# A change to a kernel

A Trainium2 kernel in raw Bass. Each change is traced through the code before it is run; then its result is given, and at the end why.

## The inputs

From the reference program:

~~~python
D_MODEL = 1024
BATCH = 1
SEQ = 256
DEPTH = 2
MEM_LEN = 256
EPS = 1e-6
RW_HEAD = 64
RW_HEADS = D_MODEL // RW_HEAD
RW_DECAY_LORA = 64
RW_AAA_LORA = 64
RW_MV_LORA = 32
RW_GN_EPS = 64e-5
GDN_HEAD = 128
GDN_HEADS = D_MODEL // GDN_HEAD
GDN_CONV = 4
GDN_CHUNK = 64
MLA_HEADS = 8
MLA_HEAD = D_MODEL // MLA_HEADS
MLA_Q_RANK = 256
MLA_KV_RANK = 256
IDX_HEADS = 8
IDX_HEAD = 64
TOPK_MAX = 256
Q_BLOCK = 128
XA_HEADS = 4
XA_HEAD = D_MODEL // XA_HEADS
D_FF = 2816
N_EXPERTS = 8
TOP_K = 2
D_FF_EXPERT = 3584
N_DENSE = (DEPTH + 1) // 2
N_MOE = DEPTH // 2
A_SPLITS = (D_MODEL, D_MODEL, D_MODEL, RW_DECAY_LORA, RW_AAA_LORA)
B_SPLITS = (3 * D_MODEL, GDN_HEADS, GDN_HEADS)
C_SPLITS = (MLA_Q_RANK, MLA_KV_RANK, IDX_HEAD, IDX_HEADS)
A_IN = sum(A_SPLITS)
B_IN = sum(B_SPLITS)
C_IN = sum(C_SPLITS)
G_IN = 3 * D_MODEL
D_IN = A_IN + B_IN + C_IN + G_IN
kernel_name = 'hybrid_rwkv7_gdn_dsa_moe_block'
~~~

The reference program's inputs, by name, type and shape:

~~~text
x: float32 [1, 256, 1024]
mem: float32 [1, 256, 1024]
norm_mix: float32 [2, 1024]
w_in: float32 [2, 1024, 9944]
rw_mu: float32 [2, 3200]
rw_w0: float32 [2, 1024]
rw_w2: float32 [2, 64, 1024]
rw_a0: float32 [2, 1024]
rw_a2: float32 [2, 64, 1024]
rw_k_k: float32 [2, 1024]
rw_k_a: float32 [2, 1024]
rw_r_k: float32 [2, 16, 64]
rw_gn_g: float32 [2, 1024]
rw_gn_b: float32 [2, 1024]
rw_v0: float32 [1, 1024]
rw_v1: float32 [1, 1024, 32]
rw_v2: float32 [1, 32, 1024]
gdn_conv: float32 [2, 4, 3072]
gdn_A_log: float32 [2, 8]
gdn_dt_bias: float32 [2, 8]
gdn_norm_g: float32 [2, 128]
mla_q_norm: float32 [2, 256]
mla_w_uq: float32 [2, 256, 1024]
mla_kv_norm: float32 [2, 256]
mla_w_uk: float32 [2, 256, 8, 128]
mla_w_uv: float32 [2, 256, 8, 128]
idx_w_q: float32 [2, 256, 512]
idx_k_g: float32 [2, 64]
idx_k_b: float32 [2, 64]
w_mix_out: float32 [2, 1024, 1024]
mem_norm: float32 [1024]
norm_xattn: float32 [2, 1024]
xa_w_q: float32 [2, 1024, 1024]
xa_w_kv: float32 [2, 1024, 2048]
xa_w_o: float32 [2, 1024, 1024]
norm_ffn: float32 [2, 1024]
ffn_w_gate: float32 [1, 1024, 2816]
ffn_w_up: float32 [1, 1024, 2816]
ffn_w_down: float32 [1, 2816, 1024]
moe_router: float32 [1, 1024, 8]
moe_w_gate: float32 [1, 8, 1024, 3584]
moe_w_up: float32 [1, 8, 1024, 3584]
moe_w_down: float32 [1, 8, 3584, 1024]
final_norm: float32 [1024]
~~~

## The kernel

This version passes the check below. Parts that the changes do not touch are left out, as marked.

~~~python
import math
from contextlib import ExitStack
import numpy as np
import concourse.bass as bass
from concourse import mybir
F32 = mybir.dt.float32
ALU = mybir.AluOpType
ACT = mybir.ActivationFunctionType
AX = mybir.AxisListType
P = 128
D = 1024
T = 256
# ... lines 13 to 44 left out
CONSTS = [("ident", 128), ("ones", 128), ("blk", 128), ("maskbd", 128), ("antibd", 128),
          ("maskGA", 128), ("maskGB", 128), ("gdnmask", 256), ("level", 128 * LEVELS),
# ... lines 47 to 51 left out
def make_consts():
# ... lines 53 to 57 left out
    c = {
        "ident": s == t, "ones": np.ones((P, P)), "blk": same, "maskbd": same, "antibd": ~same,
        "maskGA": np.where(t < 64, strict, incl), "maskGB": np.where(t < 64, incl, strict),
        "gdnmask": np.concatenate([np.where(s < t, -1.0, 0.0), np.where(s <= t, 1.0, 0.0)], 1),
        "level": np.concatenate([(s // (2 * b) == t // (2 * b)) & ((s // b) % 2 == 1) & ((t // b) % 2 == 0)
# ... lines 63 to 67 left out
    c["fill"] = np.concatenate([np.where(k <= q + P * a, 0.0, FILL) for a in range(TT)], 1)
    return np.concatenate([np.asarray(c[n], np.float32).reshape(P, w) for n, w in CONSTS], 1)
SEMS = ("in_dma par_dma mem_dma out_dma slot0 slot1 slot2 weights_used mixers_done "
# ... lines 71 to 77 stand in the diff
        "ml_sq ml_ss ml_ms ml_sd ml_n kI_m kI_v kI_var kI_ms kI_sd kI_n ix_full ix_rl ix_free "
        "at_L at_max at_exp at_p at_T at_PT at_O at_Of mix_full "
        "fslot0 fslot1 fslot2 fslot3 fslot4 fslot5 w_hi w_lo wb_used f_hi act_f gu_full silu act_t down_full rt_full rt_l rt_d rt_e").split()
class Counter:
# ... lines 82 to 85 left out
    def inc(self, name):
        self.sent[name] = self.sent.get(name, 0) + 1
        self.latest = name
        return self.sems[name], 1
    def last(self):
        return self.sems[self.latest], self._at(self.latest, self.sent[self.latest])
    def need(self, name, k=1, spare=0, view=None):
        n = self.seen[name, view] = self.seen.get((name, view), 0) + k
        return self._at(name, n - spare) if n > spare else None
    def skip(self, name, k, view=None):
        self.seen[name, view] = self.seen.get((name, view), 0) + k
# ... lines 97 to 105 left out
def build(nc, x, mem, consts, params, w_in, w2, a2, v1, v2, w_uq, w_uk, w_uv, w_qI, w_mix, xa_q, xa_kv, xa_o,
          ff_g, ff_u, ff_d, router, me_g, me_u, me_d, final_norm, out, stop=None):
    ctx = ExitStack()
    with ctx:
        def sb(name, shape):
            return ctx.enter_context(nc.sbuf_tensor(name, shape, F32))
        S = {n: ctx.enter_context(nc.semaphore(n)) for n in SEMS}
# ... lines 113 to 119 left out
        ring = sb("ring", [P, MIX_SLOTS * SLOT])
        gates = sb("gates", [P, TT, NE])
        rout = sb("rout", [P, KT, NE])
# ... lines 123 to 129 stand in the diff
        def view(buf, start, *shape):
            v = buf[:, start:start + math.prod(shape)]
            names = "abcd"[:len(shape)]
            if len(shape) > 1:
                v = v.rearrange(f"p ({' '.join(names)}) -> p {' '.join(names)}", **dict(zip(names, shape)))
            return v
        def area(*shape):
            nonlocal at
            v = view(arena, at, *shape)
            at += math.prod(shape)
            assert at <= MIXF
            return v
        yflat = yacc[:, :, :].rearrange("p a b -> p (a b)")
        xn = view(arena, NORM_AT, TT, D)
        sqj = view(arena, NORM_AT + TT * D, D)
        rkv = area(24, T)
        branch = rkv[:, 0:KT, :]
        BASE = at
        raw = area(4, 260)
        gate = area(4, T)
        at = BASE
# ... lines 151 to 160 stand in the diff
        gbt = area(TT, 16)
        ke, qe = area(4, T), area(4, T)
        kq = area(TT, 2, P)
# ... lines 164 to 171 stand in the diff
        qI = area(4, T)
        rl = area(4, T)
        at = BASE + 1040 + 1024
        cqk = area(4, T)
        kI = area(T)
        wI = area(TT, 8)
        mt = area(6, T)
        vt = area(TT, D)
        score, negm = area(TT, T), area(TT, T)
        m8 = area(8)
        Lm, Pr, PT = area(2, 2 * T), area(2, 2 * T), area(2, 2 * T)
        amax, asum, ainv = area(2, 2), area(2, 2), area(2, 2)
        at = 0
        def parts(*shape):
            a = area(math.prod(shape)).bitcast(mybir.dt.bfloat16)
            return [view(a, i * math.prod(shape), *shape) for i in range(2)]
        w_parts = [parts(FFN_SLOT) for _ in range(FFN_BUFS)]
# ... lines 189 to 192 left out
        def C(name, a=0, b=None):
            lo, w = CCOL[name]
            return cs[:, lo + a:lo + (w if b is None else b)]
        def pc(l, name, j=0):
            return par[:, l, PCOL[name] + j:PCOL[name] + j + 1]
        def b4(ap, n=4):
            return ap.unsqueeze(1).to_broadcast([ap.shape[0], n, ap.shape[1]])
        def bk(i, lo=0, w=512):
            return bank[i][:, lo:lo + w]
        def bk4(i):
            return bank[i][:, :].rearrange("p (a b) -> p a b", a=4)
# ... lines 204 to 257 left out
        def _(sp):
# ... lines 259 to 274 left out
            def load_ffn(chunks, done=0):
                for ch in chunks:
# ... lines 277 to 282 left out
                    for _, shape, src, _, _ in ch:
                        sp.dma_start(view(ring, (n % FFN_BUFS) * FFN_SLOT, *shape), src
# ... lines 285 to 308 left out
        def _(pe):
# ... lines 310 to 313 left out
            def tr(o, i_):
                return tr_(o, i_, C("ident")[0:i_.shape[0], 0:i_.shape[0]])
# ... lines 316 to 319 left out
            def chunk(slots, ndma=1):
                s, _ = pe_s.next(slots)
# ... lines 322 to 341 left out
            def proj_chunks(n, src):
                for _ in range(n):
# ... lines 344 to 356 left out
            def norm():
                pe.wait_ge(S["norm_xn"], c.need("norm_xn", 2))
                for b in range(4):
                    for k in (2 * b, 2 * b + 1):
                        for t in range(TT):
                            m = tr(bk(4 + b, (k % 2) * 256 + t * P, P), xn[:, t, k * P:(k + 1) * P])
                            if not k and not t:
                                release(m)
# ... lines 365 to 385 stand in the diff
                proj(w[:, 0:1024].rearrange("p (k n) -> p k n", k=KT), 1, feat)
                wl = w[:, 1024:2048]
# ... lines 388 to 400 left out
                for j in range(RW_PAIRS):
                    jj = j % 4
# ... lines 403 to 407 left out
                    release(mm(bk(4, 0, T), C("blk"), tmp[:, 5, :], start=True, stop=True))
                    pe.wait_ge(S["rw_bon"], c.need("rw_bon"))
                    mm(bk(4, T, T), C("blk"), tmp[:, 7, :], start=True, stop=True).then_inc(S["rw_sums"], 1)
                    pe.wait_ge(S["rw_fm"], c.need("rw_fm"))
                    pe.wait_ge(S["rw_vv"], c.need("rw_vv"))
                    for q in range(4):
                        tr(bk(5, q * P, P), BK[:, q, :])
                    for q in range(4):
                        m = tr(bk(6, q * P, P), VV[:, q, :])
                        if q == 3:
                            m.then_inc(S["rw_tr"], 1)
                    for q in range(4):
                        mm(bk(7, q * P, P), BK[0:64, q, :], ZR[0:64, jj, q, :], start=True, stop=True)
                    for q in range(4):
                        m = mm(bk(2, q * P, P), BK[64:128, q, :], ZR[64:128, jj, q, :], start=True, stop=True)
                        if q == 3:
# ... lines 424 to 430 stand in the diff
                    mm(bk(5), C("blk"), branch[:, 2 * i:2 * i + 2, :], start=True, stop=True).then_inc(S["gn_m"], 1)
                    pe.wait_ge(S["gn_sq"], c.need("gn_sq"))
                    mm(bk(6), C("blk"), tmp[:, 0:2, :], start=True, stop=True).then_inc(S["gn_v"], 1)
                    pe.wait_ge(S["gn_y"], c.need("gn_y"))
                proj_chunks(2, feat)
            def recur_rw():
                def outputs(b, rhs, q, sig):
                    for jj in range(4):
                        o = bk(b, jj * P, P)
                        if q:
                            mm(o, ZR[:, jj, q, :], Sst[:, jj, :], start=True, stop=False)
                        mm(o[:, 0:64], GA[:, jj, q, :], rhs[:, jj, 0:64], start=not q, stop=not q)
                        m = mm(o[:, 64:128], GB[:, jj, q, :], rhs[:, jj, 64:128], start=not q, stop=True)
                        if jj == 3:
                            m.then_inc(S[sig], 1)
                for q in range(RW_CHUNKS):
                    if q:
                        pe.wait_ge(S["rc_Sn"], c.need("rc_Sn"))
                    outputs(6, Vad[:, :, q, :], q, "rc_P1")
                    pe.wait_ge(S["rc_R"], c.need("rc_R"))
                    for jj in range(4):
                        m = mm(bk(7, jj * P, P), XT[:, jj, q, :], Rbd[:, jj, :], start=True, stop=True)
                        if jj == 3:
                            m.then_inc(S["rc_U"], 1)
                    pe.wait_ge(S["rc_UV"], c.need("rc_UV"))
                    if q < RW_CHUNKS - 1:
                        for jj in range(4):
                            m = mm(bk(3, jj * P, P), BKt[:, jj, q, :], UV[:, jj, :], start=True, stop=True)
                            if jj == 3:
                                m.then_inc(S["rc_S"], 1)
                    outputs(2, UV, q, "rc_P2")
                    pe.wait_ge(S["rc_O"], c.need("rc_O"))
                    due = c.need("rc_Of", 1, spare=1)
                    if due is not None:
                        pe.wait_ge(S["rc_Of"], due)
                    for jj in range(4):
                        m = tr(bk(4, jj * P, P), Oad[:, jj, :])
                        if jj == 3:
                            m.then_inc(S["rc_OT"], 1)
                pe.wait_ge(S["rc_Of"], c.need("rc_Of", 0))
            def gdn(l):
# ... lines 472 to 480 left out
                for t in range(TT):
                    release(tr(bk(4, 16 * t, 8), g8[0:8, t * P:(t + 1) * P]))
                    m = tr(bk(4, 16 * t + 8, 8), b8[0:8, t * P:(t + 1) * P])
# ... lines 484 to 486 left out
                for h in range(GH):
                    hh = h % 4
                    sel = C("sel", P * h, P * h + P)[0:8]
# ... lines 490 to 492 left out
                    mm(bk(2), C("ones"), gt[:, 0:2, :], start=True, stop=True).then_inc(S["gd_ss"], 1)
# ... lines 494 to 498 left out
                    tr(bk(6, 0, P), gt[:, 3, 0:P])
                    for t in range(TT):
                        m = tr(bk(6, (1 + t) * P, P), rkv[:, 16 + h, t * P:(t + 1) * P])
                        if t:
# ... lines 503 to 512 stand in the diff
                    mm(bk(2), C("ones"), gt[:, 0:2, :], start=True, stop=True).then_inc(S["gt_ss"], 1)
                pe.wait_ge(S["gn_y"], c.need("gn_y"))
                proj_chunks(2, feat)
            def recur_gd():
                for t in range(TT):
# ... lines 518 to 524 left out
                    for i in range(4):
                        m = mm(bk(6, i * P, P), gXT[:, i, t, :], gR[:, i, :], start=True, stop=True)
# ... lines 527 to 529 left out
                    if t == 0:
                        for i in range(4):
                            m = mm(bk(7, i * P, P), ktm[:, i, :], gV[:, i, :], start=True, stop=True)
                            if i == 3:
                                m.then_inc(S["gr_S"], 1)
                    for i in range(4):
# ... lines 536 to 538 left out
                        m = mm(o, gV[:, i, :], gAT[:, i, t, :], start=not t, stop=True)
# ... lines 540 to 542 left out
            def attention(heads, kt):
# ... lines 544 to 552 left out
                for h in range(heads):
# ... lines 554 to 556 left out
                    for s in range(TT):
                        for qt in range(TT):
                            m = tr(bk(4 + h % 2, 256 * s + P * qt, P), Pr[:, h % 2, qt * 256 + s * P:qt * 256 + (s + 1) * P])
# ... lines 560 to 572 left out
            def mla(l):
# ... lines 574 to 584 left out
                for i in range(4):
                    m = mm(bk(2, 256 * (i // 2), T), C("ones"), mt[:, i, :], start=i % 2 == 0, stop=i % 2 == 1)
# ... lines 587 to 590 left out
                mm(bk(3, 0, T), C("blk"), kI, start=True, stop=True).then_inc(S["kI_m"], 1)
                pe.wait_ge(S["kI_v"], c.need("kI_v"))
                mm(bk(3, T, T), C("blk"), mt[:, 4, :], start=True, stop=True).then_inc(S["kI_var"], 1)
# ... lines 594 to 638 left out
            def weights_of(*shape):
# ... lines 640 to 642 left out
                return [view(w_parts[b][i], 0, *shape) for i in range(2)]
            def ffn(steps):
                for f in range(steps):
                    wg = weights_of(KT, 2 * P)
                    wu = weights_of(KT, 2 * P)
                    for j in range(2):
                        b = ngu[0] % 4
                        ngu[0] += 1
                        due = c.need("act_t", 1, spare=4, view="bank")
                        if due is not None:
                            pe.wait_ge(S["act_t"], due)
                        for col, w in ((0, wg), (T, wu)):
                            for n, (wi, xi) in enumerate(PASSES):
# ... lines 656 to 665 left out
                    for j in range(2):
                        pe.wait_ge(S["act_t"], c.need("act_t"))
                        for t in range(TT):
                            for h in range(2):
                                for n, (wi, xi) in enumerate(PASSES):
# ... lines 671 to 719 left out
        def _(act):
            c = Counter(S)
            sc = nc.scalar
            def norm(src, gain, l, dst):
# ... lines 724 to 731 left out
                for k in range(KT):
# ... lines 733 to 735 left out
                    sc.activation(dst[:, k, :], bk(4 + k // 2, (k % 2) * 256, T), ACT.Copy, scale=pc(l, gain, k)).then_inc(*c.inc("feat_ready"))
            nproj = [0]
            def evac(dst, f=ACT.Copy, **kw):
                n = nproj[0] % 2
                nproj[0] += 1
                act.wait_ge(S["proj_full"], c.need("proj_full"))
# ... lines 742 to 747 stand in the diff
                    if due is not None:
                        act.wait_ge(S["gate_free"], due)
                    evac(gate[:, j % 4, :], ACT.Sigmoid)
            def rwkv(l):
# ... lines 752 to 757 left out
                if l == 0:
                    act.wait_ge(*c.last())
                    sc.activation(vfirst[:, :, :], rkv[:, 16:24, :], ACT.Copy).then_inc(*c.inc("act_step"))
                act.wait_ge(*c.last())
                sc.activation(lora[0:64, :], lora[0:64, :], ACT.Tanh).then_inc(*c.inc("rkv_ready"))
                if l:
                    act.wait_ge(S["vlow_full"], c.need("vlow_full"))
                    act.wait_ge(*c.last())
                    sc.activation(vlo[0:32, :], bk(2, 0, T)[0:32], ACT.Copy).then_inc(*c.inc("vlow"))
# ... lines 767 to 773 left out
                for j in range(RW_PAIRS):
# ... lines 775 to 777 left out
                    sc.activation(VV[0:64, :, 64:128], rkv[0:64, 16 + j, :].rearrange("p (a b) -> p a b", a=4), ACT.Copy).then_inc(*c.inc("act_step"))
                    act.wait_ge(*c.last())
                    sc.activation(VV[64:128, :, 0:64], rkv[64:128, 16 + j, :].rearrange("p (a b) -> p a b", a=4), ACT.Copy).then_inc(*c.inc("rw_vv"))
# ... lines 781 to 795 left out
                    act.wait_ge(S["rw_tr"], c.need("rw_tr"))
                    act.wait_ge(*c.last())
# ... lines 798 to 803 stand in the diff
                            for lo in (0, 64):
                                act.wait_ge(*c.last())
                                sc.activation(branch[lo:lo + 64, j - 3:j + 1, 64 * q:64 * q + 64], bk4(4)[lo:lo + 64, :, 64 - lo:128 - lo], ACT.Copy).then_inc(*c.inc("rc_Of" if lo else "act_step"))
# ... lines 807 to 811 left out
            def gdn(l):
# ... lines 813 to 838 left out
                for h in range(GH):
                    hh = h % 4
# ... lines 841 to 852 left out
                    act.wait_ge(*c.last())
                    sc.activation(ktm[:, hh, :], bk(6, 0, P), ACT.Copy, scale=small[:, 32 + h:33 + h]).then_inc(*c.inc("act_step"))
# ... lines 855 to 860 stand in the diff
                            sc.activation(branch[:, h - 3:h + 1, t * P:(t + 1) * P], bk4(3 + t), ACT.Copy).then_inc(*c.inc("gr_Of"))
                for i in range(4):
# ... lines 863 to 866 left out
            def attention(heads, kt, masked):
                for h in range(heads):
# ... lines 869 to 875 left out
                    sc.activation(PT[:, h % 2, :], bk(4 + h % 2), ACT.Copy).then_inc(*c.inc("at_PT"))
                    for d in range(kt):
# ... lines 878 to 880 left out
                        sc.activation(branch[:, j, :], bk(6 + j % 2, 0, T), ACT.Copy).then_inc(*c.inc("at_Of"))
# ... lines 882 to 922 left out
            def high_part():
# ... lines 924 to 930 left out
                sc.activation(w_parts[b][0], ring[:, b * FFN_SLOT:(b + 1) * FFN_SLOT], ACT.Copy).then_inc(*c.inc("w_hi"))
# ... lines 932 to 943 left out
            sc.activation(small[0:1, 78:79], par[0:1, 0, 0:1], ACT.Copy).then_inc(*c.inc("act_step"))
            act.wait_ge(S["mem_dma"], 16)
            norm(yflat.rearrange("p (a b) -> p a b", a=TT), "mem_norm", 0, memf)
            act.wait_ge(S["in_dma"], 16)
            for l in range(LAYERS):
# ... lines 949 to 968 left out
                sc.activation(feat_parts[0], feat[:, :, :], ACT.Copy).then_inc(*c.inc("f_hi"))
                for _ in range(3):
# ... lines 971 to 986 left out
        def _(dve):
            c = Counter(S)
            v = nc.vector
            def norm(src, final=False):
                dve.wait_ge(S["norm_ss"], c.need("norm_ss", 2))
                v.tensor_scalar(small[:, 2:4], small[:, 0:2], 1.0 / D, EPS, ALU.mult, ALU.add).then_inc(*c.inc("norm_ms"))
# ... lines 993 to 996 left out
                for t in range(TT):
                    if final:
                        if t == 0:
                            dve.wait_ge(S["par_dma"], 64)
                        v.scalar_tensor_tensor(yflat[:, t * D:(t + 1) * D], src[:, t, :], small[:, 6 + t:7 + t],
# ... lines 1002 to 1010 left out
            def gated(first, last):
                for j in range(KT):
# ... lines 1013 to 1016 left out
                    else:
                        v.tensor_tensor(branch[:, j, :], gate[:, j % 4, :], branch[:, j, :], ALU.mult).then_inc(*c.inc("gate_free"))
# ... lines 1019 to 1039 stand in the diff
                pad_raw()
                for n in range(25):
                    dst = rkv[:, n, :] if n < 24 else lora
                    dve.wait_ge(S["proj_evac"], c.need("proj_evac"))
                    v.tensor_tensor(dst, raw[:, n % 4, 2:258], raw[:, n % 4, 3:259], ALU.subtract).then_inc(*c.inc("dve_step"))
# ... lines 1045 to 1051 stand in the diff
                        d = tmp[:, 2 + j % 2, :]
                        v.tensor_tensor(d, vfirst[:, j, :], rkv[:, 16 + j, :], ALU.subtract).then_inc(*c.inc("dve_step"))
                        dve.wait_ge(*c.last())
                        dve.wait_ge(S["vres_sig"], c.need("vres_sig"))
                        v.tensor_tensor(d, d, tmp[:, j % 2, :], ALU.mult).then_inc(*c.inc("dve_step"))
                        dve.wait_ge(*c.last())
                        v.tensor_tensor(rkv[:, 16 + j, :], rkv[:, 16 + j, :], d, ALU.add).then_inc(*c.inc("vres_done"))
                        dve.wait_ge(*c.last())
                for lo in (0, 64):
                    v.memset(VV[lo:lo + 64, :, lo:lo + 64], 0.0).then_inc(*c.inc("dve_step"))
                    dve.wait_ge(*c.last())
                for j in range(RW_PAIRS):
                    jj = j % 4
# ... lines 1065 to 1067 left out
                    for q in range(4):
                        s = slice(64 * q, 64 * q + 64)
                        v.tensor_tensor_scan(tmp[:, 1, s], C("ones")[:, 0:64], tmp[:, 0, s], 0.0, ALU.mult, ALU.add).then_inc(*c.inc("dve_step"))
# ... lines 1071 to 1077 left out
                    v.tensor_scalar(t_(12), t_(8), -1.0, pc(l, "k_a", j), ALU.add, ALU.mult).then_inc(*c.inc("dve_step"))
                    dve.wait_ge(*c.last())
                    v.scalar_tensor_tensor(t_(10), t_(12), 1.0, k_, ALU.add, ALU.mult).then_inc(*c.inc("dve_step"))
# ... lines 1081 to 1084 left out
                    v.tensor_scalar(t_(11), bk(4, 0, T), EPS, None, ALU.add).then_inc(*c.inc("rw_nrm"))
                    dve.wait_ge(*c.last())
                    v.tensor_tensor(k_, bk(4, T, T), v_, ALU.mult).then_inc(*c.inc("dve_step"))
# ... lines 1088 to 1091 left out
                    v.tensor_tensor(t_(9), t_(9), t_(11), ALU.mult).then_inc(*c.inc("dve_step"))
                    dve.wait_ge(*c.last())
                    v.tensor_tensor(t_(12), t_(9), t_(8), ALU.mult).then_inc(*c.inc("dve_step"))
                    dve.wait_ge(*c.last())
                    dve.wait_ge(S["rw_exp"], c.need("rw_exp"))
                    for lo in (0, 64):
# ... lines 1098 to 1100 left out
                        v.scalar_tensor_tensor(ZR[p_, jj, :, za], f(9), -1.0, f(4), ALU.mult, ALU.mult).then_inc(*c.inc("dve_step"))
                        dve.wait_ge(*c.last())
                        v.tensor_tensor(ZR[p_, jj, :, zb], r4(rkv[p_, j, :]), f(3), ALU.mult).then_inc(*c.inc("dve_step"))
                        dve.wait_ge(*c.last())
                        v.tensor_tensor(BK[p_, :, za], f(12), f(6), ALU.mult).then_inc(*c.inc("dve_step"))
                        dve.wait_ge(*c.last())
                        v.tensor_tensor(BK[p_, :, zb], f(10), f(6), ALU.mult).then_inc(*c.inc("dve_step"))
                        dve.wait_ge(*c.last())
                    v.tensor_copy(wc[:, jj, :], tmp[:, 3, 63:T:64]).then_inc(*c.inc("rw_fm"))
                    dve.wait_ge(*c.last())
                    dve.wait_ge(S["rw_G"], c.need("rw_G"))
                    v.tensor_tensor(GA[:, jj], bk4(7), b4(C("maskGA")), ALU.mult).then_inc(*c.inc("dve_step"))
# ... lines 1113 to 1123 stand in the diff
                    o = branch[:, 2 * i:2 * i + 2, :]
                    b2 = lambda n: bank[n][:, :].rearrange("p (a b) -> p a b", a=2)
                    dve.wait_ge(S["gn_m"], c.need("gn_m"))
                    v.scalar_tensor_tensor(o, b2(5), -1.0 / 64, o, ALU.mult, ALU.add).then_inc(*c.inc("dve_step"))
# ... lines 1128 to 1131 left out
                    v.tensor_scalar(tmp[:, 2:4, :], b2(6), 1.0 / 64, GN_EPS, ALU.mult, ALU.add).then_inc(*c.inc("gn_var"))
# ... lines 1133 to 1136 left out
                    v.tensor_tensor(o, o, tmp[:, 6:8, :], ALU.mult).then_inc(*c.inc("dve_step"))
                    dve.wait_ge(*c.last())
                    for j in (2 * i, 2 * i + 1):
                        v.tensor_scalar(branch[:, j, :], branch[:, j, :], pc(l, "gn_g", j), pc(l, "gn_b", j), ALU.mult, ALU.add).then_inc(*c.inc("dve_step"))
                        dve.wait_ge(*c.last())
                    v.tensor_tensor(o, o, rkv[:, 8 + 2 * i:10 + 2 * i, :], ALU.add).then_inc(*c.inc("gn_y"))
                    dve.wait_ge(*c.last())
                gated(True, False)
            def recur_rw(j):
                for q in range(RW_CHUNKS):
                    dve.wait_ge(S["rc_P1"], c.need("rc_P1"))
                    v.tensor_tensor(Rbd, bk4(6), b4(C("maskbd")), ALU.mult).then_inc(*c.inc("rc_R"))
                    dve.wait_ge(*c.last())
                    dve.wait_ge(S["rc_U"], c.need("rc_U"))
                    v.tensor_tensor(UV, bk4(7), Vad[:, :, q, :], ALU.add).then_inc(*c.inc("rc_UV"))
                    dve.wait_ge(*c.last())
                    more = q < RW_CHUNKS - 1
                    if more:
                        dve.wait_ge(S["rc_S"], c.need("rc_S"))
                        if q:
                            v.tensor_tensor(Stmp, bk4(3), Sst, ALU.add).then_inc(*c.inc("dve_step"))
                            dve.wait_ge(*c.last())
                    dve.wait_ge(S["rc_P2"], c.need("rc_P2"))
                    v.tensor_tensor(Oad, bk4(2), b4(C("antibd")), ALU.mult).then_inc(*c.inc("rc_O"))
                    dve.wait_ge(*c.last())
                    if more:
                        for jj in range(4):
                            v.scalar_tensor_tensor(Sst[:, jj, :], Stmp[:, jj, :] if q else bk(3, jj * P, P),
                                                     wc[:, jj, q:q + 1], C("maskbd"), ALU.mult, ALU.mult).then_inc(*c.inc("rc_Sn" if jj == 3 else "dve_step"))
                            dve.wait_ge(*c.last())
            def gdn(l):
                pad_raw()
                for n in range(24):
# ... lines 1170 to 1173 left out
                    for i in range(1, 4):
                        v.scalar_tensor_tensor(dst, raw[:, n % 4, i:i + 256], pc(l, "conv", 24 * i + n), dst,
                                                 ALU.mult, ALU.add).then_inc(*c.inc("raw_free" if i == 3 else "dve_step"))
# ... lines 1177 to 1179 left out
                v.tensor_tensor(ab[0:8, 2, :], ab[0:8, 2, :], ab[0:8, 3, :], ALU.add).then_inc(*c.inc("dve_step"))
                dve.wait_ge(*c.last())
                v.tensor_scalar(ab[0:8, 2, :], ab[0:8, 2, :], small[0:8, 8:9], -1.0, ALU.mult, ALU.mult).then_inc(*c.inc("dve_step"))
                dve.wait_ge(*c.last())
                for t in range(TT):
                    s = slice(t * P, t * P + P)
                    v.tensor_tensor_scan(g8[0:8, s], C("ones")[0:8, :], ab[0:8, 2, s], 0.0, ALU.mult, ALU.add).then_inc(*c.inc("gd_g" if t else "dve_step"))
                    dve.wait_ge(*c.last())
                dve.wait_ge(S["gd_gT"], c.need("gd_gT"))
                v.tensor_copy(gbt, bk(4, 0, 32).rearrange("p (a b) -> p a b", a=2)).then_inc(*c.inc("dve_step"))
                dve.wait_ge(*c.last())
                t2 = lambda ap: ap.rearrange("p (a b) -> p a b", a=2)
                for h in range(GH):
                    hh = h % 4
                    q_, k_ = rkv[:, h, :], rkv[:, 8 + h, :]
                    v.tensor_tensor(gt[:, 0, :], q_, q_, ALU.mult).then_inc(*c.inc("dve_step"))
# ... lines 1196 to 1199 left out
                    v.tensor_scalar(gt[:, 4:6, :], t2(bk(2)), EPS, None, ALU.add).then_inc(*c.inc("gd_nrm"))
# ... lines 1201 to 1203 left out
                        v.tensor_scalar(dec[:, t, :], bk(3, t * P, P), gbt[:, t, h:h + 1], 0.0, ALU.subtract, ALU.min).then_inc(*c.inc("dve_step"))
                        dve.wait_ge(*c.last())
                    v.tensor_scalar(small[:, 24 + h:25 + h], gbt[:, 0, h:h + 1], -1.0, bk(3, P - 1, 1), ALU.mult, ALU.add).then_inc(*c.inc("gd_dif"))
# ... lines 1207 to 1210 left out
                    v.tensor_tensor(gt[:, 3, :], k_, gt[:, 7, :], ALU.mult).then_inc(*c.inc("dve_step"))
                    dve.wait_ge(*c.last())
                    v.scalar_tensor_tensor(kq[:, :, 1, :], t2(q_), P ** -0.5, t2(gt[:, 6, :]), ALU.mult, ALU.mult).then_inc(*c.inc("dve_step"))
                    dve.wait_ge(*c.last())
                    v.tensor_tensor(kq[:, :, 0, :], t2(gt[:, 3, :]), t2(bk(3, T, T)), ALU.mult).then_inc(*c.inc("dve_step"))
                    dve.wait_ge(*c.last())
                    v.tensor_tensor(ke[:, hh, :], gt[:, 3, :], gt[:, 2, :], ALU.mult).then_inc(*c.inc("dve_step"))
                    dve.wait_ge(*c.last())
                    v.tensor_tensor(t2(qe[:, hh, :]), kq[:, :, 1, :], t2(gt[:, 2, :]), ALU.mult).then_inc(*c.inc("gd_fm"))
# ... lines 1220 to 1224 left out
                                      dec.unsqueeze(2).to_broadcast([P, TT, 2, P]), ALU.mult).then_inc(*c.inc("dve_step"))
                    dve.wait_ge(*c.last())
                    v.tensor_tensor(gNT[:, hh], m[:, :, 0, :], b4(C("gdnmask", 0, P), 2), ALU.mult).then_inc(*c.inc("dve_step"))
# ... lines 1228 to 1236 stand in the diff
                    o = branch[:, 2 * i:2 * i + 2, :]
                    v.tensor_tensor(gt[:, 0:2, :], o, o, ALU.mult).then_inc(*c.inc("gt_sq"))
                    dve.wait_ge(*c.last())
                    dve.wait_ge(S["gt_ss"], c.need("gt_ss"))
                    v.tensor_scalar(gt[:, 2:4, :], t2(bk(2)), 1.0 / P, EPS, ALU.mult, ALU.add).then_inc(*c.inc("gt_ms"))
# ... lines 1242 to 1248 left out
            def recur_gd(h0):
                for t in range(TT):
# ... lines 1251 to 1253 left out
                    else:
                        dve.wait_ge(S["gr_in"], c.need("gr_in"))
                        v.tensor_tensor(gR, src, bk4(5), ALU.subtract).then_inc(*c.inc("dve_step"))
                        dve.wait_ge(*c.last())
                        src = gR
                    for i in range(4):
                        v.tensor_scalar(gR[:, i, :], src[:, i, :], gbt[:, t, 8 + h0 + i:9 + h0 + i], None, ALU.mult).then_inc(*c.inc("gr_R" if i == 3 else "dve_step"))
                        dve.wait_ge(*c.last())
                    dve.wait_ge(S["gr_V"], c.need("gr_V"))
                    v.tensor_copy(gV, bk4(6)).then_inc(*c.inc("gr_Vs"))
                    dve.wait_ge(*c.last())
                    if t == 0:
                        dve.wait_ge(S["gr_S"], c.need("gr_S"))
                        v.tensor_copy(gS, bk4(7)).then_inc(*c.inc("gr_Ss"))
                        dve.wait_ge(*c.last())
            def attention(heads, masked):
                neg = negm.rearrange("p a b -> p (a b)")
                for h in range(heads):
                    dve.wait_ge(S["at_L"], c.need("at_L"))
                    if masked:
                        v.tensor_tensor(Lm[:, h % 2, :], bk(2 + h % 2), neg, ALU.add).then_inc(*c.inc("dve_step"))
# ... lines 1275 to 1278 left out
                    v.tensor_reduce(amax[:, h % 2, :], src.rearrange("p (a b) -> p a b", a=2), AX.X, ALU.max,
# ... lines 1280 to 1288 left out
            def mla(l):
# ... lines 1290 to 1293 left out
                v.scalar_tensor_tensor(kI, bk(3, 0, T), -1.0 / 64, kI, ALU.mult, ALU.add).then_inc(*c.inc("dve_step"))
# ... lines 1295 to 1298 left out
                v.tensor_scalar(mt[:, 4, :], bk(3, T, T), 1.0 / 64, EPS, ALU.mult, ALU.add).then_inc(*c.inc("kI_ms"))
                dve.wait_ge(*c.last())
                v.tensor_scalar(mt[:, 0:2, :], bk(2).rearrange("p (a b) -> p a b", a=2), 1.0 / 256, EPS,
                                  ALU.mult, ALU.add).then_inc(*c.inc("ml_ms"))
# ... lines 1303 to 1308 left out
                v.tensor_scalar(kI, kI, pc(l, "kI_b"), None, ALU.add).then_inc(*c.inc("kI_n"))
# ... lines 1310 to 1319 left out
                for n in range(16):
# ... lines 1321 to 1326 left out
                    else:
                        v.scalar_tensor_tensor(score[:, qt, :], rl[:, n % 4, :], w_, score[:, qt, :], ALU.mult, ALU.add).then_inc(*c.inc("ix_free"))
                        dve.wait_ge(*c.last())
                v.tensor_tensor(score, score, C("fill").rearrange("p (a b) -> p a b", a=2), ALU.add).then_inc(*c.inc("dve_step"))
                dve.wait_ge(*c.last())
                for qt in range(TT):
                    for _ in range(TOPK // 8):
# ... lines 1334 to 1337 left out
                v.tensor_scalar(negm, score, (FILL + TAKEN) / 2, -1.0, ALU.is_le, ALU.add).then_inc(*c.inc("dve_step"))
                dve.wait_ge(*c.last())
                v.scalar_tensor_tensor(negm, negm, 1e30, C("fill").rearrange("p (a b) -> p a b", a=2), ALU.mult, ALU.add).then_inc(*c.inc("dve_step"))
# ... lines 1341 to 1344 left out
            def residual():
                for h in range(2):
                    for t in range(TT):
                        dve.wait_ge(S["mix_full"], c.need("mix_full"))
                        o = xt[:, t, h * 512:(h + 1) * 512]
                        v.tensor_tensor(o, bk(4 + 2 * h + t), o, ALU.add).then_inc(*c.inc("x_new"))
# ... lines 1351 to 1359 left out
            def ffn(steps, e=None, more=False):
# ... lines 1361 to 1376 left out
                for t in range(TT):
                    for h in range(2):
                        o = xt[:, t, h * 512:(h + 1) * 512]
                        if e is None:
                            v.tensor_tensor(o, bk(4 + 2 * t + h), o, ALU.add).then_inc(*c.inc("x_new"))
                        else:
                            v.scalar_tensor_tensor(o, bk(4 + 2 * t + h), gates[:, t, bass.ds(e, 1)], o, ALU.mult, ALU.add
                                                   ).then_inc(*c.inc("x_new"))
                dve.wait_ge(*c.last())
            def route():
                lg = small[:, 48:64].rearrange("p (a b) -> p a b", a=2)
                s1, s2, cum, l2 = (view(rtmp, 16 * i, 2, 8) for i in range(4))
# ... lines 1389 to 1391 left out
                def first_max(src, m, s):
                    v.tensor_reduce(m, src, AX.X, ALU.max).then_inc(*c.inc("dve_step"))
                    dve.wait_ge(*c.last())
                    v.tensor_tensor(s, src, m.unsqueeze(2).to_broadcast([P, TT, NE]), ALU.is_equal).then_inc(*c.inc("dve_step"))
                    dve.wait_ge(*c.last())
                    for t in range(TT):
                        v.tensor_tensor_scan(cum[:, t, :], C("ones")[:, 0:NE], s[:, t, :], 0.0, ALU.mult, ALU.add).then_inc(*c.inc("dve_step"))
                        dve.wait_ge(*c.last())
                    v.scalar_tensor_tensor(s, cum, 1.0, s, ALU.is_equal, ALU.mult).then_inc(*c.inc("dve_step"))
# ... lines 1401 to 1403 left out
                v.scalar_tensor_tensor(l2, s1, -1e30, lg, ALU.mult, ALU.add).then_inc(*c.inc("dve_step"))
# ... lines 1405 to 1410 left out
                v.tensor_scalar(p2, e2, 1.0, None, ALU.add).then_inc(*c.inc("dve_step"))
# ... lines 1412 to 1414 left out
                v.tensor_tensor(p2, e2, p1, ALU.mult).then_inc(*c.inc("dve_step"))
                dve.wait_ge(*c.last())
                v.tensor_tensor(s1, s1, p1.unsqueeze(2).to_broadcast([P, TT, NE]), ALU.mult).then_inc(*c.inc("dve_step"))
                dve.wait_ge(*c.last())
                v.tensor_tensor(s2, s2, p2.unsqueeze(2).to_broadcast([P, TT, NE]), ALU.mult).then_inc(*c.inc("dve_step"))
                dve.wait_ge(*c.last())
                v.tensor_tensor(gates[:, :, :], s1, s2, ALU.add).then_inc(*c.inc("dve_step"))
# ... lines 1422 to 1424 left out
            norm(yflat.rearrange("p (a b) -> p a b", a=TT))
            dve.wait_ge(S["in_dma"], 16)
            for l in range(LAYERS):
# ... lines 1428 to 1448 left out
                v.tensor_tensor(feat_parts[1], feat[:, :, :], feat_parts[0], ALU.subtract).then_inc(*c.inc("dve_step"))
                for _ in range(3):
# ... lines 1451 to 1506 left out
~~~

## The check

Each version is built for the chip and then run in the instruction-level simulator with its race detector on. The run must end, and the outputs must be finite and agree with the reference within bounds. A version can fail by a data race, a semaphore race, a deadlock, NaN or inf, wrong values, a read of memory that it has not written, or a refusal by the build. The simulator fills memory that was never written with NaN and refuses most reads of bytes that still belong to an earlier tile. The race detector takes semaphore waits and drains, with what follows from them, as order. Queue order serves between TensorE's matmuls and transposes, except in the row-tile case below; on another engine it does not order a compute instruction's write after an earlier compute instruction's read, whatever the distance. It also counts as data races, when nothing orders them, two engines on one PSUM bank and 32-partition quadrant, reads included; two matmuls from different row tiles of one tiling mode into one bank and quadrant; and two Pool instructions in which different Q7 cores both read or both write the same 16 partitions, the cores being counted from each operand's start partition. A wait on an engine's compute instruction covers its earlier compute instructions. Most reads of SBUF or PSUM bytes last written under another tensor's name are refused, padding included.

## Change 1, to the kernel above

~~~diff
--- before.py
+++ after.py
@@ -71,7 +71,7 @@
         "dve_step act_step norm_ss norm_ms norm_sd norm_xn norm_T feat_ready x_new "
         "proj_full proj_evac raw_free gate_free rkv_ready vlow_full vlow vres_full vres_sig vres_done "
         "rw_lora rw_sig rw_cum rw_exp rw_kksq rw_bon rw_sums rw_nrm rw_sqrt rw_vv rw_fm rw_tr rw_G rw_tm rw_N "
-        "inv_Y inv_Ym inv_D inv_X rc_P1 rc_R rc_U rc_UV rc_P2 rc_S rc_O rc_Sn rc_OT rc_Of "
+        "inv_Y inv_Ym inv_D inv_X inv_T inv_XT rc_P1 rc_R rc_U rc_UV rc_P2 rc_S rc_O rc_Sn rc_OT rc_Of "
         "gn_m gn_sq gn_v gn_var gn_sd gn_y merged "
         "gd_ab gd_abs gd_g gd_gT gd_sq gd_ss gd_nrm gd_sqrt gd_bc gd_eg gd_fm gd_kk gd_dif gd_dec gd_N gd_tr gd_tm "
         "gr_in gr_R gr_V gr_Vs gr_S gr_Ss gr_O gr_Of gt_sq gt_ss gt_ms gt_sd "
@@ -123,7 +123,7 @@
         rtmp = sb("rtmp", [P, 64])
         small = sb("small", [P, 80])
         yacc = sb("yacc", [P, KT, T])
-        MIXF = 25632
+        MIXF = 26144
         NORM_AT = 16384
         arena = sb("arena", [P, MIXF])
         at = 0
@@ -151,10 +151,12 @@
         tmp = area(14, T)
         lora, vlo = area(T), area(T)
         ZR, BKt, Vad, GA, GB, XT = (area(4, 4, P) for _ in range(6))
-        NT = area(4, P)
+        NT12 = area(8, P)
+        NT = [NT12[:, 0:4], NT12[:, 4:8]]
         Rbd, UV, Oad, Sst, Stmp = (area(4, P) for _ in range(5))
         wc = area(4, 4)
-        X, Ym, BK, VV = (view(yflat, 512 * i, 4, P) for i in range(4))
+        X1, Ym1, BK, VV = (view(yflat, 512 * i, 4, P) for i in range(4))
+        X, Ym = [X1, Rbd], [Ym1, UV]
         at = BASE
         gt = area(10, T)
         g8, b8, ab = area(T), area(T), area(4, T)
@@ -164,8 +166,11 @@
         dec = area(TT, P)
         gNT, gXT, gAT = area(4, TT, P), area(4, TT, P), area(4, TT, P)
         ktm, vtm = area(4, P), area(4, TT, P)
-        gX, gYm = area(4, P), area(4, P)
+        gX1, gYm1 = area(4, P), area(4, P)
         gR, gV, gS = area(4, P), area(4, P), area(4, P)
+        gX, gYm = [gX1, gR], [gYm1, gV]
+        def heads2(a, i):
+            return a[:, 2 * i:2 * i + 2].rearrange("p a b c -> p (a b) c")
         qf = branch
         at = KT * T
         kf = area(KT, T)
@@ -365,21 +370,35 @@
                             if k % 2 and t == 1:
                                 m.then_inc(S["norm_T"], 1)
                 pe.wait_ge(S["feat_ready"], c.need("feat_ready", 8))
-            def invert(levels, nt, xtv, xv, yv, b0):
+            def invert(levels, sets):
                 for b in range(levels):
-                    for i in range(4):
-                        m = mm(bk(b0, i * P, P), nt[:, i, :], xv[:, i, :] if b else C("ident"), start=True, stop=True)
-                        if i == 3:
-                            m.then_inc(S["inv_Y"], 1)
-                    pe.wait_ge(S["inv_Ym"], c.need("inv_Ym"))
-                    if 0 < b < levels - 1:
-                        for i in range(4):
-                            mm(bk(b0 + 1, i * P, P), xtv[:, i, :], yv[:, i, :], start=True, stop=True)
-                    for i in range(4):
-                        m = mm(bk(b0 + 2, i * P, P), yv[:, i, :], xtv[:, i, :] if b else C("ident"), start=True, stop=True)
-                        if i == 3:
-                            m.then_inc(S["inv_D"], 1)
+                    for i, (nt, xtv, xv, yv) in enumerate(sets):
+                        if b:
+                            pe.wait_ge(S["inv_X"], c.need("inv_X"))
+                        for k in range(4):
+                            m = mm(bk(2 + i, k * P, P), nt[:, k, :], xv[:, k, :], start=True, stop=True) if b else tr(bk(2 + i, k * P, P), nt[:, k, :])
+                            if k == 3:
+                                m.then_inc(S["inv_Y"], 1)
+                        if b:
+                            for k in range(4):
+                                m = tr(bk(4 + i, k * P, P), xv[:, k, :])
+                                if k == 3:
+                                    m.then_inc(S["inv_T"], 1)
+                    if b:
+                        for i, (nt, xtv, xv, yv) in enumerate(sets):
+                            pe.wait_ge(S["inv_XT"], c.need("inv_XT"))
+                            pe.wait_ge(S["inv_Ym"], c.need("inv_Ym"))
+                            for k in range(4):
+                                m = mm(bk(2 + i, k * P, P), xtv[:, k, :], yv[:, k, :], start=True, stop=True)
+                                if k == 3:
+                                    m.then_inc(S["inv_D"], 1)
+                for i, (nt, xtv, xv, yv) in enumerate(sets):
                     pe.wait_ge(S["inv_X"], c.need("inv_X"))
+                    for k in range(4):
+                        m = tr(bk(4 + i, k * P, P), xv[:, k, :])
+                        if k == 3:
+                            m.then_inc(S["inv_T"], 1)
+                pe.wait_ge(S["inv_XT"], c.need("inv_XT", len(sets)))
             def rwkv(l):
                 proj_chunks(6, feat)
                 w = chunk(MIX_SLOTS, 5 if l else 3)
@@ -424,7 +443,8 @@
                             m.then_inc(S["rw_G"], 1)
                     pe.wait_ge(S["rw_tm"], c.need("rw_tm"))
                     pe.wait_ge(S["rw_N"], c.need("rw_N"))
-                    invert(6, NT, XT[:, jj], X, Ym, 3)
+                    if j % 2:
+                        invert(6, [(NT[i], XT[:, jj - 1 + i], X[i], Ym[i]) for i in range(2)])
                     if jj == 3:
                         recur_rw()
                 for i in range(4):
@@ -503,10 +523,8 @@
                             m.then_inc(S["gd_tr"], 1)
                     pe.wait_ge(S["gd_N"], c.need("gd_N"))
                     pe.wait_ge(S["gd_tm"], c.need("gd_tm"))
-                    if h % 2:
-                        invert(7, gNT[:, hh - 1:hh + 1].rearrange("p a b c -> p (a b) c"),
-                               gXT[:, hh - 1:hh + 1].rearrange("p a b c -> p (a b) c"), gX, gYm, 2)
                     if hh == 3:
+                        invert(7, [(heads2(gNT, i), heads2(gXT, i), gX[i], gYm[i]) for i in range(2)])
                         recur_gd()
                 for i in range(4):
                     pe.wait_ge(S["gt_sq"], c.need("gt_sq"))
@@ -742,6 +760,12 @@
                 act.wait_ge(*c.last())
                 sc.activation(dst, bk(n, 0, 256) if dst.shape[-1] != 8 else
                   bk(n, 0, 16).rearrange("p (a b) -> p a b", a=2), f, **kw).then_inc(*c.inc("proj_evac"))
+            def inverted(levels, sets):
+                for _ in range(levels):
+                    for i, xtv in enumerate(sets):
+                        act.wait_ge(S["inv_T"], c.need("inv_T"))
+                        act.wait_ge(*c.last())
+                        sc.activation(xtv, bk4(4 + i), ACT.Copy).then_inc(*c.inc("inv_XT"))
             def gates_of():
                 for j in range(KT):
                     due = c.need("gate_free", 1, spare=4)
@@ -798,6 +822,8 @@
                     sc.activation(BKt[:, j % 4], bk4(5), ACT.Copy).then_inc(*c.inc("act_step"))
                     act.wait_ge(*c.last())
                     sc.activation(Vad[:, j % 4], bk4(6), ACT.Copy).then_inc(*c.inc("rw_tm"))
+                    if j % 2:
+                        inverted(6, [XT[:, j % 4 - 1 + i] for i in range(2)])
                     if j % 4 == 3:
                         for q in range(RW_CHUNKS):
                             act.wait_ge(S["rc_OT"], c.need("rc_OT"))
@@ -855,6 +881,7 @@
                     act.wait_ge(*c.last())
                     sc.activation(vtm[:, hh].rearrange("p a b -> p (a b)"), bk(6, P, T), ACT.Copy).then_inc(*c.inc("gd_tm"))
                     if hh == 3:
+                        inverted(7, [heads2(gXT, i) for i in range(2)])
                         for t in range(TT):
                             act.wait_ge(S["gr_O"], c.need("gr_O"))
                             act.wait_ge(*c.last())
@@ -1019,21 +1046,21 @@
                         dve.wait_ge(*c.last())
                         v.tensor_tensor(yacc[:, j, :], yacc[:, j, :], branch[:, j, :], ALU.add).then_inc(*c.inc("merged" if last and j == KT - 1 else "dve_step"))
                         dve.wait_ge(*c.last())
-            def inverted(levels, xtv, xv, yv, b0):
-                ident = b4(C("ident"))
+            def inverted(levels, sets):
                 for b in range(levels):
-                    dve.wait_ge(S["inv_Y"], c.need("inv_Y"))
-                    v.tensor_tensor(yv, bk4(b0), b4(C("level", P * b, P * b + P)), ALU.mult).then_inc(*c.inc("inv_Ym"))
-                    dve.wait_ge(*c.last())
-                    if b == 0:
-                        v.tensor_tensor(xv, ident, yv, ALU.add).then_inc(*c.inc("dve_step"))
-                        dve.wait_ge(*c.last())
-                    dve.wait_ge(S["inv_D"], c.need("inv_D"))
-                    if 0 < b < levels - 1:
-                        v.tensor_tensor(xv, bk4(b0 + 1), xv, ALU.add).then_inc(*c.inc("dve_step"))
-                        dve.wait_ge(*c.last())
-                    v.tensor_tensor(xtv, bk4(b0 + 2), xtv if b else ident, ALU.add).then_inc(*c.inc("inv_X"))
-                    dve.wait_ge(*c.last())
+                    for i, (xv, yv) in enumerate(sets):
+                        dve.wait_ge(S["inv_Y"], c.need("inv_Y"))
+                        v.tensor_tensor(yv, bk4(2 + i), b4(C("level", P * b, P * b + P)), ALU.mult).then_inc(*c.inc("inv_Ym" if b else "dve_step"))
+                        dve.wait_ge(*c.last())
+                        if b == 0:
+                            v.tensor_tensor(xv, b4(C("ident")), yv, ALU.add).then_inc(*c.inc("inv_X"))
+                            dve.wait_ge(*c.last())
+                    if b:
+                        for i, (xv, yv) in enumerate(sets):
+                            dve.wait_ge(S["inv_D"], c.need("inv_D"))
+                            v.tensor_tensor(xv, bk4(2 + i), xv, ALU.add).then_inc(*c.inc("inv_X"))
+                            dve.wait_ge(*c.last())
+                dve.wait_ge(S["inv_XT"], c.need("inv_XT", levels * len(sets)))
             def r4(ap):
                 return ap.rearrange("p (a b) -> p a b", a=4)
             def rwkv(l):
@@ -1045,7 +1072,7 @@
                     dve.wait_ge(*c.last())
                     v.scalar_tensor_tensor(dst, dst, pc(l, "mu", n), raw[:, n % 4, 3:259], ALU.mult, ALU.add).then_inc(*c.inc("raw_free"))
                     dve.wait_ge(*c.last())
-                v.memset(NT, 0.0).then_inc(*c.inc("dve_step"))
+                v.memset(NT12, 0.0).then_inc(*c.inc("dve_step"))
                 dve.wait_ge(*c.last())
                 if l:
                     for j in range(KT):
@@ -1113,11 +1140,12 @@
                     dve.wait_ge(*c.last())
                     v.tensor_tensor(GB[:, jj], bk4(2), b4(C("maskGB")), ALU.mult).then_inc(*c.inc("dve_step"))
                     dve.wait_ge(*c.last())
-                    v.tensor_copy(NT[0:64, :, 0:64], GA[0:64, jj, :, 0:64]).then_inc(*c.inc("dve_step"))
-                    dve.wait_ge(*c.last())
-                    v.tensor_copy(NT[64:128, :, 64:128], GB[64:128, jj, :, 64:128]).then_inc(*c.inc("rw_N"))
-                    dve.wait_ge(*c.last())
-                    inverted(6, XT[:, jj], X, Ym, 3)
+                    v.tensor_copy(NT[j % 2][0:64, :, 0:64], GA[0:64, jj, :, 0:64]).then_inc(*c.inc("dve_step"))
+                    dve.wait_ge(*c.last())
+                    v.tensor_copy(NT[j % 2][64:128, :, 64:128], GB[64:128, jj, :, 64:128]).then_inc(*c.inc("rw_N"))
+                    dve.wait_ge(*c.last())
+                    if j % 2:
+                        inverted(6, [(X[i], Ym[i]) for i in range(2)])
                     if jj == 3:
                         recur_rw(j)
                 for i in range(4):
@@ -1228,9 +1256,8 @@
                     dve.wait_ge(*c.last())
                     v.tensor_tensor(gAT[:, hh], m[:, :, 1, :], b4(C("gdnmask", P, 2 * P), 2), ALU.mult).then_inc(*c.inc("gd_N"))
                     dve.wait_ge(*c.last())
-                    if h % 2:
-                        inverted(7, gXT[:, hh - 1:hh + 1].rearrange("p a b c -> p (a b) c"), gX, gYm, 2)
                     if hh == 3:
+                        inverted(7, [(gX[i], gYm[i]) for i in range(2)])
                         recur_gd(h - 3)
                 dve.wait_ge(S["gr_Of"], c.need("gr_Of", 4))
                 for i in range(4):
~~~

### Trace

1. Hunks in order.
- SEMS: adds `inv_T` and `inv_XT`.
- `MIXF` goes from 25632 to 26144.
- `NT12 = area(8, P)` is split into two `NT`. `X, Ym = [X1, Rbd], [Ym1, UV]`.
- GDN: `gX, gYm = [gX1, gR], [gYm1, gV]`, plus `heads2`.
- PE `invert`: two sets, products in banks 2 and 3, transposes in banks 4 and 5.
- PE calls: RWKV at odd `j`, GDN at `hh == 3`.
- ACT: a new `inverted` copies banks 4 and 5 into `xtv`, with two calls.
- DVE: `inverted` is rewritten, `NT12` gets the memset, `NT[j % 2]` the copies, and the calls move to match.

2. Arena space. BASE = 24*256 = 6144. `tmp` ends at 9728, `lora, vlo` at 10240, the six 2048-wide areas at 22528, `NT12` at 23552, five areas of 512 at 26112, and `wc` at 26128. That is at most 26144, with the same 16 spare as before (25616 of 25632). GDN runs 6144+2560+512+1024+32+2048+512+256+3072+512+1024+1024+1536 = 20256, which fits. The arena grows by 2048 bytes per partition. The whole SBUF total cannot be formed, because the ring and constant sizes are left out.

3. Counts for RWKV (6 levels, 2 sets).
- `inv_Y`: PE gives 12, DVE takes 12.
- `inv_Ym`: `"inv_Ym" if b else "dve_step"` gives 10, and PE waits 10 under `if b`.
- `inv_D`: 10 and 10.
- `inv_X`: DVE gives 2 at b=0 and 10 later. PE takes 10 in the levels and 2 in the tail.
- `inv_T`: PE gives 10 plus 2, ACT takes `levels` * 2 = 12.
- `inv_XT`: ACT gives 12, PE takes 10 plus `len(sets)` = 12, DVE takes 12.

For GDN with 7 levels the figures are 14, 12, 12, 14, 14, 14. Each semaphore has one incrementing engine, so no wait can be met by a foreign increment. The body of `_at` is left out, but its arguments balance.

4. First trips. At b=0 PE transposes `nt` into banks 2 and 3 with no wait. DVE masks into `yv`, then writes `xv = ident + yv` and sends `inv_X`. At b=1, i=0, PE waits for `inv_X` 1, writes Y into bank 2 and tr(xv) into bank 4. For i=1 it waits for 2 and uses banks 3 and 5. It then waits for `inv_XT` 1 and `inv_Ym` 1 and writes D into bank 2. DVE masks both Y before it waits for either `inv_D`. ACT copies bank 4, then 5. No engine waits on something issued behind its own wait, so no cycle forms. At b=2, i=0, PE waits for `inv_X` 3, DVE's update of set 0 in b=1, whose D is already issued. At b=5 the pattern is the same. The tail waits for 11 and 12, transposes both, and takes two `inv_XT`.

5. Can two engines meet in one PSUM bank? Bank 2 is rewritten by D only after `inv_Ym` (DVE's read is done), and by the next Y only after `inv_X` (DVE's read of D is done). Bank 3 is alike. Bank 4 at b+1 is written after PE took `inv_XT` of level b; the tail's banks 4 and 5 follow the b=5 waits. DVE stays on 2 and 3 while ACT stays on 4 and 5. The rule that any two engines on one bank and quadrant collide, reads included (the Trainium skill's PSUM page), is met.

6. Write after read in SBUF. ACT overwrites `xtv` at b+1 after `inv_T` of b+1, whose transpose follows the D matmuls of b on PE. The Trainium skill's TensorE page states that matmuls start and end in program order, so that wait covers them. DVE overwrites `xv` after `inv_D` of its set, issued after both reads of `xv`, and overwrites `yv` after the next `inv_Y`. ACT's `act.wait_ge(*c.last())` and DVE's waits after each op order their own streams.

7. Same result? The old step was X += xtv.T @ Ym and XT += Ym.T @ XT. The new one keeps the first and makes XT by transposing X. At b=0, `tr(nt)` equals nt.T @ ident. The last level now updates X too, so the final transpose contains it, as the old last XT update did. The masks `level` 0 to 5 or 0 to 6 are unchanged. Values agree apart from rounding.

8. Entry into the RWKV inversion at j=1. PE has waited for `rw_tm` (ACT has read 5 and 6) and `rw_N` (DVE has read 7, 2 and 4). Those are the last printed operations of each engine for the pair, so banks 2 to 5 are free, whatever the omitted lines read earlier. `NT[0]` holds j=0 and `NT[1]` holds j=1; PE writes into `XT[:, jj - 1 + i]` through ACT's `XT[:, j % 4 - 1 + i]`: 0,1 for j=1 and 2,3 for j=3. The pairing matches.

9. The removed inversion at even j took waits with it. At j=0, DVE no longer learns that ACT finished `BKt` and `Vad`. Does DVE at j=1 hit anything they touch? They read banks 5 and 6 and write `BKt`, `Vad`; before the inversion DVE next writes `tmp`, `rkv`, `BK`, `ZR[jj+1]`, `wc`, `GA`, `GB` and `NT[1]`. `BK` at j=1 overwrites what PE read at j=0: both the transposes and the matmuls precede `rw_G`, which DVE waited for. `VV` is rewritten by ACT after it waited for `rw_tr`. PE starts j=1 after `rw_tm` and `rw_N`, so its writes into banks 4 to 7 and 2 meet no reader. ACT's exp of j=0 was waited for through `rw_exp`. The opening lines of the pair loops are left out; nothing printed conflicts.

10. `NT[0]` rewritten at j=2: DVE's final wait for 12 `inv_XT` implies that PE passed every read of `NT`. Its zero blocks come from `v.memset(NT12, 0.0)`, and only the diagonal 64-blocks are written later, so nothing unwritten is read.

11. `Rbd` and `UV` as set 1 scratch. The tail transpose reads `X[1]` = `Rbd`; in `recur_rw` DVE rewrites `Rbd` after `rc_P1`, later on PE, and `UV` after `rc_U`. Going back, j=5's mask writes `UV` after an `inv_Y` that follows all of PE's recurrence reads. At j=3 `X1`, `Ym1` lie in yflat 0 to 1023, apart from `BK`, `VV` at 1024 to 2047.

12. `XT` passes from DVE to ACT as writer. Columns 20480 to 22528 may have held `XT` values from the layer before. ACT's write follows `inv_T`, which follows PE's wait for `rw_N` from DVE, so older DVE writes and PE reads are ordered. In `recur_rw` PE reads `XT` after its two tail `inv_XT` waits.

13. GDN. The transition h=1 to 2 now has the form of 0 to 1, which had no inversion before; only the `hh` slots differ. `gt[:, 3, :]` at h+1 is written after `gd_ss`, behind PE's transpose of it. At `hh == 3` all four `gNT` heads are written and `gd_N`, `gd_tm` close banks 2 to 6. `heads2` merges strides 256 and 128 into a regular [P, 4, P] view. `gR` and `gV` are rewritten in `recur_gd` after the last D reads: DVE passed `inv_XT` 14 first. At h=7 they are rewritten after `inv_Y`, behind PE's recurrence. PE's recurrence banks 3, 5, 6, 7 follow the tail waits for `inv_X` and `inv_XT`.

14. Operand legality. Every DVE `tensor_tensor` has one PSUM input and one SBUF input, or two SBUF inputs from partition 0. ACT reads fp32 PSUM and writes SBUF. Outputs fill exactly one bank.

15. Weighing. No fault was found. The riskiest new access is ACT's overwrite of `xtv` while PE may still read it for D; it closes with `act.wait_ge(S["inv_T"], c.need("inv_T"))`, since that increment sits behind the D matmuls. What remains open is the SBUF total and the omitted openings of the pair loops. The forecast is a pass.

Verdict before the run: it passes the check (chance of passing: 88 in 100).

### Result

The version passed the check.

## Why change 1 passed

A near version failed with a data race:

~~~text
RaceCondition: Single-core race (core 0)
WRITE(arena) without proper synchronization with prior op READ(arena) which is PE instruction #1673, but this WRITE is only synchronized with PE instructions through #1668.
Prior Instruction I-2765 :  PE Matmult wait:S[inv_X]>=62 out=[dt.float32@bank5_set:[[512, 128], [1, 128]]] in=[dt.float32@cs_set:[[3584, 128], [1, 128]], dt.float32@arena_set+18720:[[26144, 128], [1, 128]]] start_tensor_calc=True stop_tensor_calc=True is_transpose=True tile_size=(128, 128) tile_position=(0, 0) 
[cut]
~~~

From that version to this one:

~~~diff
--- before.py
+++ after.py
@@ -1061,4 +1061,5 @@
                             v.tensor_tensor(xv, bk4(2 + i), xv, ALU.add).then_inc(*c.inc("inv_X"))
                             dve.wait_ge(*c.last())
+                dve.wait_ge(S["inv_XT"], c.need("inv_XT", levels * len(sets)))
             def r4(ap):
                 return ap.rearrange("p (a b) -> p a b", a=4)
~~~

The easiest place to break is the second scratch set, which reuses recurrence buffers: `gX, gYm = [gX1, gR], [gYm1, gV]`. In its tail PE transposes `gX[1]`, which is `gR`, after DVE's last `inv_X`. Without the closing `inv_XT` wait, DVE waits for nothing behind that transpose after the last `inv_D`, yet next enters `recur_gd`, whose `v.tensor_scalar(gR[:, i, :], ...)` writes the same bytes.

`dve.wait_ge(S["inv_XT"], c.need("inv_XT", levels * len(sets)))` closes this. ACT sends the last `inv_XT` only after waiting for the `inv_T` of that transpose.

The near version lacks exactly this line. `inv_X` 62 is 4 × 12 from the first layer's RWKV calls plus 14, the tail of the first GDN call, set 1. The read is at arena+18720, where `gR` starts, and goes into bank 5. DVE was ordered through #1668; the four set 0 transposes lie between it and #1673. The message does not name the write: likely the first `gR` write of `recur_gd`.

RWKV's `X[1]` is `Rbd`, which DVE rewrites only after `rc_P1`, or after the `inv_Y` of the next inversion, both behind the tail on PE. The deciding rule is in the check's text: the detector counts semaphore waits, with what follows from them, as order. PE and DVE are separate engines, and the Trainium skill's overview says they synchronize only through semaphores.

On a chip. No chip run of this version is shown, and a pass in the simulator leaves that open.

The trace in hindsight. The forecast was right. Step 13 decided it by naming DVE's wait for `inv_XT` 14 before `gR` and `gV` are rewritten. It tied that wait to "the last D reads"; for `gR` the last reader is the tail transpose, which the near run exposed. Step 15 ranked ACT's overwrite of `xtv` as riskiest, not this one.

One item of substance is false. Step 13, "PE's recurrence banks 3, 5, 6, 7": bank 4 belongs too, since ACT reads `bk4(3 + t)` at t=1. The tail waits cover it as well. A smaller slip is in step 12: "its two tail `inv_XT` waits" is one wait, `c.need("inv_XT", len(sets))`, that takes two increments.

The arena sums, semaphore totals and first trips recount correctly. The SBUF total and the openings of the pair loops rested on left-out lines; the pass settles both for the build and simulator.

To carry over. When an inversion's second scratch set is placed in buffers that the following recurrence writes, find the last reader of each, here for `gR` a transpose issued after the writer's final signal, and name the wait that puts that reader before the next write.
